# A change to a kernel

A Trainium2 kernel in raw Bass. Each change is traced through the code before it is run; then its result is given, and at the end why.

## The inputs

From the reference program:

~~~python
D_MODEL = 1024
BATCH = 1
SEQ = 512
DEPTH = 2
CTX_LEN = 256
GRID_W = 64
D_MIX = D_MODEL
D_CONV = D_MIX // 2
CONV_WIDTH = 31
H_MLSTM = 4
D_MLSTM = D_MIX - D_CONV
HD_MLSTM = D_MLSTM // H_MLSTM
MLSTM_CHUNK = 64
N_GATES = 4
EVEN_IN = 2 * D_CONV + 4 * D_MLSTM + N_GATES * H_MLSTM
D_POOL = D_MIX // 4
POOL_WINDOWS = (2, 4, 8, 16)
POOL_GROUP = D_POOL // len(POOL_WINDOWS)
HEAD_DIM = 128
N_Q_HEADS = (D_MIX - D_POOL) // HEAD_DIM
N_KV_HEADS = 2
Q_PER_KV = N_Q_HEADS // N_KV_HEADS
D_Q = N_Q_HEADS * HEAD_DIM
D_KV = N_KV_HEADS * HEAD_DIM
ODD_IN = D_POOL + D_Q + 2 * D_KV
Q_BLOCK = 128
ROPE_THETA = 10000.0
D_FF = 256 * ((8 * D_MODEL // 3 + 255) // 256)
FFN_CONV_WIDTH = 3
N_EVEN = (DEPTH + 1) // 2
N_ODD = DEPTH // 2
EPS = 1e-6
ADA_STD = 0.5
kernel_name = 'hybrid_conv_mlstm_pool_gqa_dit_block'
~~~

The reference program's inputs, by name, type and shape:

~~~text
x: float32 [1, 512, 1024]
c: float32 [1, 1024]
ctx: float32 [1, 256, 1024]
c_ctx: float32 [1024]
ada_w: float32 [2, 1024, 6144]
ada_b: float32 [2, 6144]
mix_pre_g: float32 [2, 1024]
mix_post_g: float32 [2, 1024]
ffn_pre_g: float32 [2, 1024]
ffn_post_g: float32 [2, 1024]
ffn_w_in: float32 [2, 1024, 5632]
ffn_conv_w: float32 [2, 3, 2816]
ffn_w_out: float32 [2, 2816, 1024]
even_w_in: float32 [1, 1024, 3088]
even_w_out: float32 [1, 1024, 1024]
conv_dw_w: float32 [1, 31, 512]
conv_ln_g: float32 [1, 512]
conv_ln_b: float32 [1, 512]
mlstm_gate_b: float32 [1, 4, 4]
mlstm_norm_g: float32 [1, 512]
odd_w_in: float32 [1, 1024, 1536]
odd_w_out: float32 [1, 1024, 1024]
pool_w: float32 [1, 4, 64, 64]
pool_scale: float32 [1, 256]
q_norm_g: float32 [1, 128]
k_norm_g: float32 [1, 128]
~~~

## The kernel

This version passes the check below. Parts that the changes do not touch are left out, as marked.

~~~python
from collections import namedtuple
from contextlib import ExitStack
import numpy as np
import concourse.bass as bass
from concourse import mybir
F32 = mybir.dt.float32
F32R = mybir.dt.float32r
ALU = mybir.AluOpType
ACT = mybir.ActivationFunctionType
AX = mybir.AxisListType
P = 128
D = 1024
# ... lines 13 to 15 left out
T = LAT + CTX
# ... lines 17 to 36 left out
class Once:
    def __enter__(self):
        return 0
    def __exit__(self, *_):
        return False
class Steps:
    def __init__(self, eng, sem):
        self.eng, self.sem, self.count, self.reg, self.per, self.first = eng, sem, 0, None, 0, 0
    def done(self, ins):
        self.count += 1
        ins.then_inc(self.sem, 1)
        return self.value()
    def value(self):
        return self.count if self.reg is None else self.reg * self.per + self.count
    def wait(self, value=None):
        self.eng.wait_ge(self.sem, self.value() if value is None else value)
    def loop(self, reg, per):
        self.reg, self.per, self.first = reg, per, self.count
# ... lines 55 to 86 left out
OPENING = (0, 1, 2, 4, 5, 3, 6, 7)
EDGES = ("out0", "down02", "out1", "down12")
Chunk = namedtuple("Chunk", "vectors seq per_seq cols per_cols")
FIRST = Chunk((0,), 6, 2, 0, 1), Chunk((1,), 7, 2, 0, 1)
SECOND = Chunk((0,), 14, 0, 3, 0), Chunk((1,), 15, 0, 3, 0)
THIRD = Chunk((0,), 16, 2, 4, 2), Chunk((0,), 17, 2, 5, 2)
FOURTH = Chunk((0,), 22, 0, 10, 0), Chunk((0,), 23, 0, 11, 0)
N_SEQ = 24
EVEN = [Chunk((0, 1), q, 0, 4 + q, 0) for q in range(4)]
TAKEN = {FIRST: 3, SECOND: 9, THIRD: 11, FOURTH: 17}
BESIDE = {"out0": (4, 0, 8), "down00": (12, 0, 10)}
# ... lines 98 to 115 left out
TOUCHES = [[(q, d, t) for q in range(NT) for _, (d, t0, t1) in STEPS[q] for t in range(t0 // P, t1 // P)
# ... lines 117 to 119 left out
ITEMS = [("S", 0, q) for q in range(6)]
ITEMS += [("X", h - 1, 0) if q == "X" else ("S", h, q) for h in range(1, HEADS) for q in (0, 1, 2, 3, 4, 5, "X")]
PAIRS = {"out0": (2, 0, 1, 3), "out1": (1, 2, 0, 3)}
def build(nc, a, out):
    U, G, N_GRANULES = plan()
    TOK = token_stages()
    ctx = ExitStack()
    with ctx:
        used = {}
        def sem(name):
            if name not in used:
                used[name] = ctx.enter_context(nc.semaphore(name))
            return used[name]
        base = (nc.sbuf_base + 31) // 32 * 32
        top = nc.sbuf_usable_end
        at = [base]
        def place(name, shape, dt=F32, offset=None):
            size = int(np.prod(shape[1:])) * (2 if dt == mybir.dt.bfloat16 else 4)
            if offset is None:
                offset = at[0]
                at[0] += (size + 31) // 32 * 32
                assert at[0] <= top, (name, at[0] - top)
            assert offset + size <= top, name
            return nc.alloc_sbuf_tensor_at(name, shape, dt, offset=offset)
        x = place("x", [P, NT, D])
        H0 = at[0]
        h_hi = place("h_hi", [P, KD, T], F32R)
        h_lo = place("h_lo", [P, KD, T], F32R)
        RAW = at[0]
        raw = place("raw", [P, 2, 4, 256])
        W_HI = at[0]
        w_hi = place("w_hi", [P, 4, 4, 256], F32R)
        W_LO = at[0]
        w_lo = place("w_lo", [P, 4, 4, 256], F32R)
        W_EDGE = at[0]
        w_edge = place("w_edge", [P, 2, 4, 256], F32R)
        ident = place("ident", [P, P])
        ones = place("ones", [P, P])
        vec0 = place("vec0", [P, 92])
        vec1 = place("vec1", [P, 84])
        ffn_cw = place("ffn_cw", [P, 2, 66])
        dw_w = place("dw_w", [P, TAPS, 4])
# ... lines 162 to 170 stand in the diff
        ARENA = top // 32 * 32 - A0
        assert ARENA >= 84000, ARENA
        qkov = place("qkov", [P, 16, T], offset=A0)
        negM = place("negM", [P, 2, 2, T], offset=A0 + 8 * T * 4)
        sig_b = place("sig_b", [P, 4, T], offset=A0 + 8 * T * 4)
        v_tok = place("v_tok", [P, NT, HEADS, VW], offset=A0 + 49152)
        EP0 = A0 + 49152 + 12384
        probs_012 = place("probs_012", [P, 3, LAT], offset=EP0)
        rows = place("rows", [P, 6, T], offset=A0 + 49152)
        ln_sq = [place(f"ln_sq{t}", [P, T], offset=ADA + 8192 + 3072 * t if t < 2 else A0 + 30720 + 3072 * (t - 2))
                 for t in range(4)]
        U0 = EP0 + 6144
        conv_u = place("conv_u", [P, 5, U_LEN], offset=U0)
        ln_root = place("ln_root", [P, T], offset=ADA + 2048)
        probs_3 = place("probs_3", [P, LAT], offset=U0 + 4 * U_LEN * 4)
        probs = [probs_012[:, 0, :], probs_012[:, 1, :], probs_012[:, 2, :], probs_3[:, :]]
        h_rev = place("h_rev", [P, NT, P], offset=A0 + 4 * T * 4)
        conv_e = place("conv_e", [P, U_LEN], offset=W_EDGE + 1024)
        conv_t = [conv_u[:, 0, :], conv_e[:, :], conv_u[:, 1, :], conv_u[:, 2, :]]
        h_tok = place("h_tok", [P, NT, P], offset=(U0 + 3 * U_LEN * 4 + 31) // 32 * 32)
        merged = [place(f"merged{hd}", [P, T], offset=H0 + (KD + 4 + hd) * T * 4) for hd in range(HEADS)]
        sq_junk = place("sq_junk", [P, NT, P], offset=W_EDGE + 1024 + (U_LEN * 4 + 31) // 32 * 32)
        gcols = place("gcols", [P, 4, NT, 8], offset=W_EDGE)
        den = place("den", [P, 2, 4, 3], offset=W_EDGE + 768)
        hss = place("hss", [P, 2, NT], offset=W_EDGE + 896)
        ada_s = place("ada_s", [P, 2, 2, 512], offset=A0 + 24576)
        hid_hi = place("hid_hi", [P, 8, T], F32R, offset=A0)
# ... lines 198 to 242 left out
        acc = ctx.enter_context(nc.psum_tensor("acc", [P, 2, 2, 2 * 512], F32))
# ... lines 244 to 251 left out
        unit_done = sem("unit_done")
        set_free = [sem("set0_free"), sem("set1_free")]
        ada_full = [sem(f"ada_full{q}") for q in range(4)]
        ada_used, ada_out = sem("ada_used"), sem("ada_out")
# ... lines 256 to 263 left out
        def psum_free(eng, u, i=0):
            eng.wait_ge(set_free[u % 2], u // 2 + 1 + i)
        def psum_full(eng, u, i=0):
            eng.wait_ge(unit_done, u + 1 + 2 * i)
        def psum_read(eng, u, i=0):
            eng.wait_ge(set_free[u % 2], u // 2 + 2 + i)
# ... lines 270 to 311 left out
        def tile_taken(eng, name, a, j):
            t = TOK[name]
            if a and j == t.nt - 1:
                psum_read(eng, U[name])
# ... lines 316 to 329 left out
        vectors = [(l, src[l].rearrange("(r p) -> r p", p=P)) for l in range(2)
                   for src in [a["ada_b"]] + [a[g] for g in gains]]
        vectors += [(0, a[g][0].rearrange("(r p) -> r p", p=P)) for g in ("conv_ln_g", "conv_ln_b", "mlstm_norm_g")]
        vectors += [(1, a[g][0].rearrange("(r p) -> r p", p=P)) for g in ("pool_scale", "q_norm_g", "k_norm_g")]
        vectors += [(2 + l, a["ffn_conv_w"][l].rearrange("w (j p) -> (w j) p", p=P)) for l in range(2)]
        vectors += [(4, a["conv_dw_w"][0].rearrange("w (j p) -> (w j) p", p=P))]
        assert len(vectors) == N_VECTORS
        def load_vectors(eng, first, end):
            for q in range(first, end):
                block_, src = vectors[q]
                r = sum(v.shape[0] for b, v in vectors[:q] if b == block_)
# ... lines 341 to 345 left out
        def load_unit(sp, n, w, col, i=0):
            for part in range(2):
                load(sp, n + part, w[:, 4 * part:4 * part + 4, bass.ds(col, 256)], i)
# ... lines 349 to 355 left out
        def load_ada(sp, seq, l, cols, i=0, per=0):
            for part in range(4):
                sp.wait_ge(ada_used, 4 * seq + part + 1 + 4 * per * i)
                sp.dma_start(ada_w[:, part], w_ada[l][:, 2 * part:2 * part + 2, bass.ds(cols * 512, 512)]
                             ).then_inc(ada_full[part], 16)
        @block.sync
        def _(sp):
            sp.dma_start(ident[:, :], a["identity"]).then_inc(sem("ident_in"), 16)
# ... lines 364 to 426 left out
            def load_beside(name, w, first, order):
                seq, l, cols = BESIDE[name]
                for what, k in order:
                    if what == "k":
                        load_token(sp, name, w, first, k)
                    else:
                        load_ada(sp, seq + k, l, cols + k)
# ... lines 434 to 442 left out
            for l in range(2):
# ... lines 444 to 465 left out
                def load_up(g, off, j, i=0):
                    load_unit(sp, G[f"up{l}{g}"] + 4 * off + 2 * j, w_ffn_in[l],
                              i * 256 + ((firsts[g] + 2 * off) * P + j * D_FF), i=i)
                def up_and_chunk(g, off, j, chunk, i):
                    load_ada(sp, chunk.seq, 1, chunk.per_cols * i + chunk.cols, i, chunk.per_seq)
                    load_up(g, off + 1, j, i)
                ahead = False
                for g, off, count, chunks in SEGMENTS[l]:
                    first, name, w = firsts[g], f"down{l}{g}", w_ffn_out[l]
                    if chunks:
                        if not ahead:
                            for j in range(2):
                                load_up(g, off, j)
                        if count > 1:
                            with turns(sp, count - 1) as i:
                                for j in range(2):
                                    up_and_chunk(g, off, j, chunks[j], i)
                        last = off + count == FFN_GROUPS[g] // 2
                        i = count - 1
                        for j, c in enumerate(chunks):
                            load_ada(sp, c.seq, 1, c.per_cols * i + c.cols, i, c.per_seq)
# ... lines 487 to 489 left out
                            else:
                                load_up(g, off + count, j)
                    elif ahead:
                        with turns(sp, count - 1) as i:
                            for j in range(2):
                                load_up(g, off + 1, j, i)
                    else:
                        with turns(sp, count) as i:
                            for j in range(2):
                                load_up(g, off, j, i)
                    ahead = bool(chunks)
                    if off + count < FFN_GROUPS[g] // 2:
                        continue
                    begun = 4 if chunks else 0
                    ahead = False
                    if not l and g == 2:
                        sp.wait_ge(ada_used, 4 + 4 * N_SEQ)
                        sp.wait_ge(gates_set, 2)
                        gate_rows(2, 0, 5, 2)
                        sp.wait_ge(gates_out, 64)
                        gates_everywhere(2, gates[1], 2)
                    if name in BESIDE:
                        load_beside(name, w, first, (("c", 0), ("k", 4), ("k", 5), ("c", 1), ("k", 6), ("k", 7)))
                    else:
                        for k in range(begun, FFN_GROUPS[g]):
                            load_token(sp, name, w, first, k)
                    if not l and g == 2:
                        sp.wait_ge(gates_set, 3)
                        gate_rows(4, 1, 2, 1)
                        gate_rows(5, 1, 5, 1)
                        sp.wait_ge(gates_out, 96)
            for j in range(NL - 1):
                sp.wait_ge(x_new, TOK["down12"].chain + j + 1)
                sp.dma_start(out[0, j * P:(j + 1) * P], x[:, j, :]).then_inc(sem("out_done"), 16)
            sp.wait_ge(sem("last_half"), 1)
            sp.dma_start(out[0, LAT - P:LAT, 0:512], x[:, NL - 1, 0:512]).then_inc(sem("out_done"), 16)
# ... lines 526 to 533 stand in the diff
                    last = nc.tensor.matmul(acc[:, u % 2, 0, at_:at_ + 1], of[e][:, q * P:(q + 1) * P], ones[:, 0:1],
                                            start=True, stop=True)
            return last
        def beside_columns(pe, name, e):
            pe.wait_ge(ada_used, 4 * (BESIDE[name][0] + e) + 8)
            if name == "out0":
                pe.wait_ge(sem("merged_ready"), HEADS)
            for q in range(4):
                for x_ in range(2):
                    at_ = 8 * e + 2 * q + x_
                    last = nc.tensor.matmul(bank(1 - U[name] % 2, 1, 0)[:, at_:at_ + 1],
                                            sums_beside[name][e][x_][:, q * P:(q + 1) * P],
                                            ones[:, 0:1], start=True, stop=True)
            last.then_inc(cols_used, 1)
        def product(pe, u, n, rhs, ready, segs=SEGS[T], i=0, ada=None, of=None, halves=(0, 1), amid=None):
            s = u % 2
            psum_free(pe, u, i)
            for part in range(2):
                slot = (n + part) % 4
                pe.wait_ge(low, n + part + 5 + 4 * i)
                for kk in range(4):
                    k = 4 * part + kk
                    ready(k)
                    for m in halves:
                        c = slice(m * P, (m + 1) * P)
                        for q, (w, x_) in enumerate(((w_hi, rhs[0]), (w_hi, rhs[1]), (w_lo, rhs[0]))):
                            for t0, t1 in segs:
                                last = nc.tensor.matmul(acc[:, s, m, t0:t1], w[:, slot, kk, c], x_[:, k, t0:t1],
# ... lines 562 to 564 left out
            if ada:
                last = ada_columns(pe, u, i, ada, of or sums_of)
# ... lines 567 to 589 left out
        def turn(pe, name, j):
# ... lines 591 to 595 left out
            for k in range(KD):
                last = nc.tensor.transpose(turned_bank(name, j, k), xn[j % 2][:, k * P:(k + 1) * P], ident[:, :])
# ... lines 598 to 623 left out
        def token_products(pe, name, lhs, ready, freed=None, amid=None, begun=False):
# ... lines 625 to 628 left out
            for a in range(2):
# ... lines 630 to 654 left out
                for g in range(1 if begun and not a else 0, half):
# ... lines 656 to 658 left out
                    for j in range(nt):
                        if not g and not a and j == 4 or not g and a and not j:
                            if freed:
                                freed()
                            else:
                                psum_read(pe, d - 1)
# ... lines 665 to 678 left out
        def _(pe):
            def always(k):
                pass
            def transpose(dst, src, rows_=P):
                return nc.tensor.transpose(dst, src, ident[0:rows_, 0:rows_])
            def kept_busy(count):
                for _ in range(count):
# ... lines 686 to 753 left out
            for j in range(4):
                product(pe, U["conv"] + j, G["conv"] + 2 * j, h, always if j else first_ready,
                        ada=EVEN[j - 1] if j in (1, 2) else None, of=sums_even[j - 1] if j in (1, 2) else None)
            product(pe, U["gate"], G["gate"], h, always, halves=(0,))
            for j in range(7):
                product(pe, U["qkov"] + j, G["qkov"] + 2 * j, h, always, ada=EVEN[2] if j == 5 else None, of=sums_even[0])
# ... lines 760 to 804 left out
            for z, (kind, hd, q) in enumerate(ITEMS):
# ... lines 806 to 808 left out
                if z >= 2:
                    was, of, q_ = ITEMS[z - 2]
                    if was == "S":
                        pe.wait_ge(sem("p_ready"), 16 * of + STEPS[q_][-1][0] + 1)
                    else:
                        pe.wait_ge(sem("merged_ready"), of + 1)
# ... lines 815 to 854 left out
            def ffn(l, edge, tokens):
                segs, nt = SEGS[tokens], tokens // P
                for g, off, count, chunks in SEGMENTS[l]:
                    if not off:
                        if g:
                            pe.wait_ge(tile_free, TOK[f"down{l}{g - 1}"].tiles + nt + 2)
                        else:
# ... lines 862 to 865 left out
                            off, count = off + 1, count - 1
                    u, n = U[f"up{l}{g}"] + 2 * off, G[f"up{l}{g}"] + 4 * off
                    if count:
                        with turns(pe, count) as i:
                            for j in range(2):
                                product(pe, u + j, n + 2 * j, h, always, segs=segs, i=i, ada=chunks[j] if chunks else None, of=sums_of[j:])
                    if off + count == FFN_GROUPS[g] // 2:
# ... lines 873 to 998 left out
        def _(act):
            sa = Steps(act, sem("act_step"))
            mods_flat = mods[:, :, :, :, :].rearrange("p l c k s -> p l (c k) s")
# ... lines 1002 to 1010 left out
            def take_ada(l, u, c, i=0):
                bias = (vec0, vec1)[l]
                nv = len(c.vectors)
                for q in range(4):
                    t = 4 * c.cols + q + 4 * c.per_cols * i
                    at_ = 1008 + nv * q
                    dst = mods_flat[:, l, bass.ds(t, 1), :] if nv == 2 else mods_flat[:, l, bass.ds(t, 1), c.vectors[0]]
                    src = acc[:, u % 2, 0, at_:at_ + nv]
                    last = nc.scalar.activation(dst, src.unsqueeze(1) if nv == 2 else src, ACT.Identity, bias=bias[:, bass.ds(t, 1)])
                last.then_inc(ada_out, 1)
            def x_squares(j, q, dst):
# ... lines 1022 to 1026 left out
                nc.scalar.activation(xroot[:, 0, j:j + 1], xsq[:, j:j + 1], ACT.Sqrt, bias=eps[:, 0:1]).then_inc(x_root, 1)
# ... lines 1028 to 1059 left out
            def edge(name, l, comp):
# ... lines 1061 to 1074 left out
                for j in range(nt):
# ... lines 1076 to 1080 left out
                    if not on and j == nt - 1:
# ... lines 1082 to 1088 left out
                        nc.scalar.activation(yroot[:, 0, j:j + 1], xsq[:, NT - 1:NT], ACT.Sqrt, bias=ysq[:, j, 0:1]).then_inc(y_root, 1)
# ... lines 1090 to 1092 left out
                    nc.scalar.activation(yroot[:, 0, j:j + 1], ysq[:, j, 1:2], ACT.Sqrt, bias=ysq[:, j, 0:1]).then_inc(y_root, 1)
# ... lines 1094 to 1120 left out
            psum_full(act, U["cond"])
            nc.scalar.activation(cond[:, :, :].rearrange("p k s -> p s k"),
                                 acc[:, U["cond"] % 2, 0, 0:2 * KD].rearrange("p (s k) -> p s k", s=2), ACT.Silu
                                 ).then_inc(set_free[U["cond"] % 2], 1)
            act.wait_ge(sem("eps_set"), 1)
            nc.scalar.activation(mark[:, 5:6], eps[:, 0:1], ACT.Sqrt)
            def turned_token(j):
# ... lines 1128 to 1130 left out
                else:
                    psum_full(act, u)
                nc.scalar.activation(xT[:, :, j * P:(j + 1) * P], acc[:, u % 2, j % 2, :].rearrange("p (k t) -> p k t", k=KD),
                                     ACT.Copy).then_inc(xt_taken if j < NT - 1 else set_free[u % 2], 1)
            def take_vectors():
                psum_full(act, U["vec"])
                for dst, col, n in ((vec0[:, :], 0, 92), (vec1[:, :], 92, 84), (ffn_cw[:, 0, :], 176, 66),
                                    (ffn_cw[:, 1, :], 242, 66), (dw_w[:, :, :].rearrange("p w j -> p (w j)"), 308, 124)):
                    last = nc.scalar.activation(dst, acc[:, U["vec"] % 2, 0, 512 + col:512 + col + n], ACT.Copy)
                last.then_inc(set_free[U["vec"] % 2], 1)
# ... lines 1141 to 1162 left out
            psum_read(act, U["xt"])
# ... lines 1164 to 1173 left out
            for i in range(2):
                u, n = U["conv"] + 2 * i, G["conv"] + 4 * i
                psum_full(act, u)
                if i:
                    take_ada(0, u, EVEN[1])
                nc.scalar.activation(sig_b[:, 2 * i:2 * i + 2, :], acc[:, u % 2, :, 0:T], ACT.Sigmoid
                                     ).then_inc(set_free[u % 2], 1)
                unit_high(n + 4)
                u, n = u + 1, n + 2
                psum_full(act, u)
                if not i:
                    take_ada(0, u, EVEN[0])
# ... lines 1186 to 1188 left out
                last.then_inc(set_free[u % 2], 1)
                unit_high(n + 4)
            u = U["gate"]
            psum_full(act, u)
            act.wait_ge(sem("gate_b_in"), 64)
            nc.scalar.activation(rows[0:8, 2, :], acc[32:40, u % 2, 0, 0:T], ACT.Copy)
            nc.scalar.activation(rows[0:8, 0, :], acc[0:8, u % 2, 0, 0:T], ACT.Identity, bias=gate_b[0:8, 0:1]
                                 ).then_inc(set_free[u % 2], 1)
            unit_high(G["gate"] + 4)
            psum_read(act, u)
            sa.done(nc.scalar.activation(rows[0:8, 1, :], rows[0:8, 0, :], ACT.Abs))
            sa.wait()
            sa.done(nc.scalar.activation(rows[0:8, 1, :], rows[0:8, 1, :], ACT.Exp, scale=-1.0))
            sa.wait()
            nc.scalar.activation(rows[0:8, 1, :], rows[0:8, 1, :], ACT.Ln, bias=1.0).then_inc(sem("gate_log"), 1)
            for j in range(7):
# ... lines 1205 to 1207 left out
                psum_full(act, u)
                if j == 5:
                    take_ada(0, u, EVEN[2])
                nc.scalar.activation(qkov[:, 2 * j:2 * j + 2, :], acc[:, u % 2, :, 0:T], ACT.Sigmoid if j == 6 else ACT.Copy
                                     ).then_inc(set_free[u % 2], 1)
# ... lines 1213 to 1218 left out
            for half in range(2):
                for j in range(3 * half, 3 * half + 3):
                    if j % 3 < 2:
                        act.wait_ge(sem("v_turned"), 2 * half + j % 3 + 1)
                    else:
                        psum_full(act, u + half)
                    last = nc.scalar.activation(v_tok[:, j, :, 0:HD], v_bank(j).rearrange("p (h d) -> p h d", h=HEADS), ACT.Copy)
                last.then_inc(set_free[(u + half) % 2], 1)
# ... lines 1227 to 1239 left out
            psum_read(act, U["turned"])
# ... lines 1241 to 1251 left out
            psum_full(act, u)
            nc.scalar.activation(qkov[:, 14:16, :], acc[:, u % 2, :, 0:T], ACT.Sigmoid).then_inc(set_free[u % 2], 1)
# ... lines 1254 to 1267 left out
            def conv_high(t):
                sa.wait()
# ... lines 1270 to 1301 left out
                        if hd < HEADS - 1:
                            exps(hd + 1, 0, 0, 2)
                        else:
                            conv_silu(0)
                        act.wait_ge(sem("den_read"), hd + 1)
                        nc.scalar.activation(h_rev[:, :, :].rearrange("p (b c) t -> p b c t", b=2), head_sums_of(1), ACT.Copy
                                             ).then_inc(sem("sums_taken_rev"), 1)
                        if hd == HEADS - 1:
                            head_out(hd - 1)
            conv_high(0)
            conv_high(1)
            head_squares(HEADS - 1)
            head_root(HEADS - 1)
            conv_silu(2)
            conv_high(2)
            conv_high(3)
            granule_used(act, "out0", 0)
            take_high(G["out0"] + 4)
            head_out(HEADS - 1)
            def ffn(l, tokens):
                segs = SEGS[tokens]
                first_pair = FT // 2 * l
                act.wait_ge(sem("pads_zero"), l + 1)
                for g, off, count, chunks in SEGMENTS[l]:
                    with turns(act, count) as i:
                        u, n, pair = U[f"up{l}{g}"] + 2 * off, G[f"up{l}{g}"] + 4 * off, first_pair + sum(FFN_GROUPS[:g]) // 2 + off
                        if n in early:
# ... lines 1329 to 1339 stand in the diff
                        u, n = u + 1, n + 2
# ... lines 1341 to 1349 stand in the diff
                        unit_high(n + 4, i)
                    if off + count < FFN_GROUPS[g] // 2:
                        continue
                    name = f"down{l}{g}"
                    if g == len(FFN_GROUPS) - 1:
                        edge(name, 1, 0)
                    else:
                        for a in range(2):
                            token_part(name, a)
            edge("out0", 0, 3)
            ffn(0, T)
            def square_heads(first_tile, end_tile):
                for m in range(first_tile, end_tile):
                    if m >= 2:
                        act.wait_ge(sem("asq_used"), m - 1)
                    src, tokens = (inb[:, 2 + m, :], LAT) if m < N_Q else (kT[:, m - N_Q, :], T)
                    nc.scalar.activation(asq[:, m % 2, 0:tokens], src, ACT.Square).then_inc(sem("asq_ready"), 1)
            for j in range(4):
                u, n = U["in1"] + j, G["in1"] + 2 * j
                psum_full(act, u)
                for m in range(2):
                    last = nc.scalar.activation(inb[:, 2 * j + m, :], bank(u % 2, m, 0), ACT.Copy)
                last.then_inc(set_free[u % 2], 1)
                if j == 1:
                    act.wait_ge(sem("rotw_in"), 16)
                    for q in range(2):
                        nc.scalar.activation(rotw[:, 1 + q, :], rotw[:, 0, :], ACT.Copy, scale=vec1[:, 82 + q:83 + q]
                                             ).then_inc(sem("rotw_ready"), 1)
                if j:
                    psum_read(act, u)
# ... lines 1380 to 1389 left out
            psum_full(act, u)
            nc.scalar.activation(kT[:, :, :], acc[:, u % 2, :, 0:T], ACT.Copy).then_inc(set_free[u % 2], 1)
            psum_read(act, u)
# ... lines 1393 to 1404 left out
            def head_high(hd):
                if hd < N_Q - 1:
                    act.wait_ge(sem("pv_done"), NL * (hd + 1))
                else:
                    psum_full(act, U["att"] + 1)
                c = (hd % 2) * 512
                nc.scalar.activation(h_hi[:, 2 + hd, 0:LAT], acc[:, 1, 1, c:c + 512], ACT.Copy).then_inc(sem("o_high"), 1)
            for n in range(N_Q * NL):
# ... lines 1413 to 1418 left out
                if n == 0:
                    psum_full(act, u)
                    nc.scalar.activation(v1[:, 4:6, :], acc[:, u % 2, 1, 0:512].rearrange("p (j c) -> p j c", c=256), ACT.Copy
                                         ).then_inc(set_free[u % 2], 1)
# ... lines 1423 to 1431 left out
        def _(dve):
            sd = Steps(dve, sem("dve_step"))
            mods_flat = mods[:, :, :, :, :].rearrange("p l c k s -> p l (c k) s")
            def vt(out_, in0, in1, op):
                return nc.vector.tensor_tensor(out_, in0, in1, op)
            def ada_sums(c, of, i=0, first=0, end=KD):
                seq, nv = c.seq, len(c.vectors)
                def used(k):
                    return 4 * seq + 5 + k // 2 + 4 * c.per_seq * i
                for k in range(first, end):
                    if k % 2 == 0:
                        dve.wait_ge(ada_full[k // 2], 16 * (seq + 1) + 16 * c.per_seq * i)
                    for e, x_ in enumerate(c.vectors):
                        w, scale = ada_w[:, k // 2, k % 2, :], cond[:, k, x_:x_ + 1]
                        if not k:
                            ins = nc.vector.tensor_scalar(of[e], w, scale, None, ALU.mult)
                        else:
                            if k % 2 == 0:
                                dve.wait_ge(ada_used, used(k - 1))
                            else:
                                sd.wait(sd.value() - (nv - 1))
                            ins = nc.vector.scalar_tensor_tensor(of[e], w, scale, of[e], ALU.mult, ALU.add)
# ... lines 1454 to 1465 left out
            def gain_scale(l, comp, col, streams=2):
                for s in range(streams):
                    last = nc.vector.scalar_tensor_tensor(mods[:, l, comp, :, s], mods[:, l, comp, :, s], 1.0,
                                                          (vec1 if l else vec0)[:, col:col + KD], ALU.add, ALU.mult)
                return last
            def gain_gate(l, comp, col, streams=2):
                for s in range(streams):
                    last = vt(mods[:, l, comp, :, s], mods[:, l, comp, :, s], (vec1 if l else vec0)[:, col:col + KD], ALU.mult)
                return last
            def x_normed(j, q):
                dve.wait_ge(x_root, q + 1)
                sd.done(nc.vector.reciprocal(xroot[:, 1, j:j + 1], xroot[:, 0, j:j + 1]))
                sd.wait()
                nc.vector.tensor_scalar(xn[j % 2][:, :], x[:, j, :], xroot[:, 1, j:j + 1], None, ALU.mult).then_inc(xn_ready, 1)
            def tile_half(name, j, l, comp):
# ... lines 1481 to 1485 left out
                for k in range(4):
                    last = nc.vector.tensor_scalar(tb[j % 2][:, k, :], turned_bank(name, j, k), mods[:, l, comp + 1, k, s_:s_ + 1],
                                                   mods[:, l, comp, k, s_:s_ + 1], ALU.mult, ALU.add)
# ... lines 1489 to 1493 left out
            def summed(name, g, a, j):
# ... lines 1495 to 1502 left out
                elif g:
                    ins = vt(dst, src, dst, ALU.add)
                else:
                    ins = nc.vector.tensor_copy(dst, src)
                if a and j == t.nt - 1:
                    ins.then_inc(set_free[U[name] % 2], 1)
                else:
                    ins.then_inc(tile_free, 1)
            def beside_taken(name):
                seq, l, cols = BESIDE[name]
                of = list(BESIDE).index(name)
                dve.wait_ge(cols_used, 2 * of + 2)
                k = slice(4 * cols, 4 * cols + 8)
                vt(mods_flat[:, l, k, :], bank(1 - U[name] % 2, 1, 0)[:, 0:16].rearrange("p (t s) -> p t s", s=2),
                   (vec1 if l else vec0)[:, k].unsqueeze(2).to_broadcast([P, 8, 2]), ALU.add).then_inc(cols_taken, 1)
                dve.wait_ge(cols_taken, of + 1)
# ... lines 1519 to 1540 left out
            def edge(name, l, comp, rows_in):
# ... lines 1542 to 1568 left out
                nc.vector.tensor_scalar(ysq[:, 0:nt, 0], ysq[:, 0:nt, 0], EPS, None, ALU.add).then_inc(y_eps, 1)
# ... lines 1570 to 1572 left out
                def added(j):
# ... lines 1574 to 1579 left out
                    sd.done(nc.vector.reciprocal(yroot[:, 1, j:j + 1], yroot[:, 0, j:j + 1]))
                    sd.wait()
                    if mixer:
                        nc.vector.scalar_tensor_tensor(x[:, j, :], y[:, j, :], yroot[:, 1, j:j + 1], x[:, j, :], ALU.mult, ALU.add
                                                       ).then_inc(x_new, 1)
                        return
                    for half_, of in ((0, y[:, j, 0:512]), (1, ada_d[:, :])):
                        x_ = x[:, j, 512 * half_:512 * half_ + 512]
                        ins = nc.vector.scalar_tensor_tensor(x_, of, yroot[:, 1, j:j + 1], x_, ALU.mult, ALU.add)
                    ins.then_inc(x_new, 1)
                def last_added(j):
                    q = t.chain + j
                    dve.wait_ge(x_new, q)
                    for c in range(2):
# ... lines 1594 to 1598 left out
                        vt(y[:, j, k], last_bank(c)[:, 0:256], y[:, j, k], ALU.add).then_inc(sem("quarter_summed"), 1)
                        dve.wait_ge(sem("quarter_summed"), c + 1)
                        if c:
                            dve.wait_ge(sem("quarter_square"), 1)
                            nc.vector.tensor_tensor(ysq[:, j, 0:1], ysq[:, j, 0:1], ysq[:, j, 1:2], ALU.add
# ... lines 1604 to 1606 left out
                    sd.done(nc.vector.reciprocal(yroot[:, 1, j:j + 1], yroot[:, 0, j:j + 1]))
                    sd.wait()
                    for half_, of in ((0, y[:, j, 0:512]), (1, ada_d[:, :])):
                        x_ = x[:, j, 512 * half_:512 * half_ + 512]
                        nc.vector.scalar_tensor_tensor(x_, of, yroot[:, 1, j:j + 1], x_, ALU.mult, ALU.add
# ... lines 1612 to 1669 left out
            nc.vector.memset(mark[:, 0:1], 0.0).then_inc(set_free[0], 1)
            nc.vector.memset(mark[:, 1:2], 0.0).then_inc(set_free[1], 1)
            nc.vector.memset(mark[:, 11:12], 0.0).then_inc(sem("ffn_conv"), 1)
            def ada_1_sums(e):
                o = 2 + e
                dve.wait_ge(ada0_in[o], 16)
                for k in range(KD):
                    for x_ in range(2):
                        w, scale, of = ada_0[:, OPENING.index(o) % 6, k, :], cond[:, k, x_:x_ + 1], ada_p1[:, x_, e, :]
                        if not k:
                            ins = nc.vector.tensor_scalar(of, w, scale, None, ALU.mult)
                        else:
                            sd.wait(sd.value() - 1)
                            ins = nc.vector.scalar_tensor_tensor(of, w, scale, of, ALU.mult, ALU.add)
# ... lines 1684 to 1687 left out
            def first_mods(p):
                u = U["ada"]
                k = slice(2 * p, 2 * p + 2)
                if p == 3:
                    psum_full(dve, u)
# ... lines 1693 to 1698 left out
                ins = vt(mods[:, 0, 0:2, k, :], sums, bias, ALU.add)
                if p == 3:
                    ins.then_inc(set_free[u % 2], 1)
                    psum_read(dve, u)
                else:
                    sd.done(ins)
                    sd.wait()
                nc.vector.scalar_tensor_tensor(mods[:, 0, 1, k, :], mods[:, 0, 1, k, :], 1.0,
                                               vec0[:, 48 + 2 * p:50 + 2 * p].unsqueeze(2).to_broadcast([P, 2, 2]),
                                               ALU.add, ALU.mult).then_inc(mods0, 1)
                dve.wait_ge(mods0, p + 1)
                for kk in (2 * p, 2 * p + 1):
                    for s, (t0, t1) in enumerate(SEGS[T]):
                        last = nc.vector.tensor_scalar(h_32[kk][:, t0:t1], xT[:, kk, t0:t1], mods[:, 0, 1, kk, s:s + 1],
                                                       mods[:, 0, 0, kk, s:s + 1], ALU.mult, ALU.add)
# ... lines 1714 to 1723 left out
            psum_read(dve, U["cond"])
            ada_1_sums(0)
            psum_read(dve, U["vec"])
            psum_read(dve, U["xt"])
# ... lines 1728 to 1745 left out
            def conv_pair(t, lows):
                dve.wait_ge(sem("sig_used"), t // 2 + 1)
                sd.wait()
                for w in range(TAPS):
# ... lines 1750 to 1753 left out
                    for t_ in (t, t + 1):
# ... lines 1755 to 1758 left out
                        else:
                            sd.wait(sd.value() - 1)
                            sd.done(nc.vector.scalar_tensor_tensor(dst, src, tap, dst, ALU.mult, ALU.add))
                sd.wait()
# ... lines 1763 to 1765 left out
            psum_read(dve, U["conv"] + 1)
            gate_inputs(0)
            conv_pair(0, {0: 6, 9: 8, 15: 10, 21: 12, 28: 14})
            psum_read(dve, U["conv"] + 3)
# ... lines 1770 to 1774 left out
            sd.wait()
            def scan(dst, src, op, other):
                sd.done(nc.vector.tensor_tensor_scan(dst[0][:, con], src[0][:, con], src[0][:, con], 0.0, op, other))
                back = sd.done(nc.vector.tensor_tensor_scan(dst[1][:, ::-1], src[1][:, ::-1], src[1][:, ::-1], 0.0, op, other))
                sd.wait(back)
                sd.done(nc.vector.tensor_tensor_scan(dst[0][:, lat], src[0][:, lat], src[0][:, lat],
                                                     dst[0][:, T - 1:T], op, other))
                sd.wait()
            scan((r8[3], r8[4]), (r8[0], r8[0]), ALU.add, ALU.bypass)
            b_i = gate_b[0:8, 1:2]
            sd.done(nc.vector.scalar_tensor_tensor(r8[5], r8[2], b_i, r8[3], ALU.add, ALU.subtract))
            sd.done(nc.vector.scalar_tensor_tensor(r8[0], r8[2], b_i, r8[4], ALU.add, ALU.subtract))
            sd.wait()
            scan((r8[1], r8[2]), (r8[5], r8[0]), ALU.max, ALU.bypass)
            sd.done(vt(r8[3], r8[3], r8[1], ALU.add))
            sd.done(vt(r8[4], r8[4], r8[2], ALU.add))
            sd.wait()
# ... lines 1792 to 1795 left out
            nc.vector.tensor_copy(mark[:, 2:3], ident[:, 0:1]).then_inc(sem("conv_done"), 1)
# ... lines 1797 to 1799 left out
            for t in range(4):
                for (t0, t1), c in conv_segs:
                    x_ = conv_t[t][:, c:c + t1 - t0]
                    last = nc.vector.scalar_tensor_tensor(x_, acc[:, 1, 0, t0:t1], -1.0 / 512, x_, ALU.mult, ALU.add)
                last.then_inc(sem("conv_centred"), 1)
            for t in range(1, 4):
                sd.wait()
                dve.wait_ge(sem("ln_sq_ready"), t + 1)
                ins = vt(ln_sq[0][:, :], ln_sq[0][:, :], ln_sq[t][:, :], ALU.add)
# ... lines 1809 to 1816 left out
            def conv_normed(t):
                sd.wait()
# ... lines 1819 to 1847 left out
            def forward_sums(hd):
                dve.wait_ge(sem("p_used"), 16 * (hd + 1))
                if hd == HEADS - 1:
                    dve.wait_ge(sem("last_columns"), 1)
                    dve.wait_ge(ada_out, 3)
                    sd.done(vt(mods_flat[:, 0, 28:32, :], acc[:, 0, 1, 944:952].rearrange("p (t s) -> p t s", s=2),
                               vec0[:, 28:32].unsqueeze(2).to_broadcast([P, 4, 2]), ALU.add))
# ... lines 1855 to 1859 left out
                sd.wait()
# ... lines 1861 to 1863 left out
                sd.wait()
                sd.done(nc.vector.reciprocal(den[:, 1], den[:, 1]))
                sd.wait()
# ... lines 1867 to 1871 left out
            def reverse_sums(hd):
                dve.wait_ge(sem("sums_taken_rev"), hd + 1)
                dve.wait_ge(sem("sums_taken_fwd"), hd + 1)
                for t in range(NT):
                    last = nc.vector.scalar_tensor_tensor(h_tok[:, t, :], h_rev[:, t, :], w_[:, 6 + t:7 + t], h_tok[:, t, :],
                                                          ALU.mult, ALU.add)
                last.then_inc(sem("h_summed"), 1)
            def head_inverse(hd):
                dve.wait_ge(sem("hss_ready"), hd + 1)
                sd.done(nc.vector.tensor_scalar(hss[:, 1, :], hss[:, 0, :], 1.0 / HD, EPS, ALU.mult, ALU.add))
                sd.wait()
# ... lines 1883 to 1894 left out
            for z, (kind, hd, q) in enumerate(ITEMS):
                dve.wait_ge(sem("slot_full"), z + 1)
                if kind == "X":
# ... lines 1898 to 1918 left out
                if q == 5 and not hd:
                    head_end(z, hd)
            last = HEADS - 1
            gain_gate(0, 2, 56).then_inc(gates_set, 1)
            reverse_sums(last)
            conv_low(0)
            conv_low(1)
            head_low(last - 1)
            head_inverse(last)
            ada_sums(beside[0], sums_e[0], first=2, end=4)
            head_normed(last)
            ada_sums(beside[0], sums_e[0], first=4, end=6)
            conv_low(2)
            conv_low(3)
            take_low(G["out0"] + 4)
            ada_sums(beside[0], sums_e[0], first=6)
            psum_full(dve, U["mlstm"] + 1)
            for m in range(2):
                c = slice(m * T // 2, (m + 1) * T // 2)
                ins = nc.vector.scalar_tensor_tensor(merged[last][:, c], bank(0, m, 0)[:, 0:T // 2], vec0[:, 88 + last:89 + last],
                                                     qkov[:, 12 + last, c], ALU.mult, ALU.mult)
            ins.then_inc(sem("merged_ready"), 1)
            ada_sums(beside[1], sums_e[1], end=2)
            head_low(last)
            take_low(G["out0"] + 5)
            nc.vector.tensor_copy(mark[:, 3:4], ident[:, 0:1]).then_inc(set_free[0], 1)
            nc.vector.tensor_copy(mark[:, 4:5], ident[:, 0:1]).then_inc(set_free[1], 1)
# ... lines 1946 to 1951 stand in the diff
                    last = nc.vector.memset(gpad[:, :, c:c + 1], 0.0)
                last.then_inc(sem("pads_zero"), 1)
# ... lines 1954 to 1960 stand in the diff
                            for e in range(2):
# ... lines 1962 to 1968 stand in the diff
                                if w:
                                    sd.wait(sd.value() - 1)
                                for (t0, t1), c0 in segs:
                                    src = gpad[:, m, c0 - 1 + w:c0 - 1 + w + t1 - t0]
                                    dst = hid[:, bass.ds(2 * i + (2 * off + m), 1), t0:t1]
                                    if w:
                                        ins = nc.vector.scalar_tensor_tensor(dst, src, c, dst, ALU.mult, ALU.add)
                                    else:
                                        ins = nc.vector.tensor_scalar(dst, src, c, None, ALU.mult)
                                if w == 2 and m:
                                    ins.then_inc(sem("ffn_conv"), 1)
                                else:
                                    sd.done(ins)
                        if n not in early:
                            take_low(n + 4, i)
# ... lines 1984 to 1992 stand in the diff
                        dve.wait_ge(sem("hid_high"), pair + 1 + i)
                        vt(hid_lo[:, k, 0:tokens], hid_, hid_hi[:, k, 0:tokens].bitcast(F32), ALU.subtract
                           ).then_inc(sem("hid_ready"), 1)
# ... lines 1996 to 2001 stand in the diff
                        gain_gate(1, 5, 72, 1).then_inc(gates_set, 1)
                    if off + count == FFN_GROUPS[g] // 2 and g < 2:
                        for a in range(2):
                            token_part(f"down{l}{g}", g, a)
            edge("out0", 0, 3, 32)
            ffn(0, T)
            edge("down02", 1, 0, 64)
            n, own, other = G["in1"], U["in1"] % 2, 1 - U["in1"] % 2
            dve.wait_ge(h_tile, 2 * NT)
            sd.done(nc.vector.memset(pu[:, :, :], 0.0))
            sd.wait()
            psum_read(dve, U["in1"])
            sd.done(nc.vector.tensor_copy(pu[:, :, 8:8 + LAT], inb[:, 0:2, :]))
            sd.wait()
            sd.done(vt(ps2[:, :, 1:PW], pu[:, :, 0:PW - 1], pu[:, :, 1:PW], ALU.add))
            sd.wait()
            sd.done(vt(ps4[:, :, 2:PW - 1], ps2[:, :, 1:PW - 2], ps2[:, :, 3:PW], ALU.add))
            unit_low(n + 6)
            c8 = slice(8, 8 + LAT)
            def head_means(pairs, src, cols):
                dve.wait_ge(sem("asq_used"), 2 * pairs)
                nc.vector.tensor_scalar(acol[:, cols], src[:, 0:cols.stop - cols.start], 1.0 / HD, EPS, ALU.mult, ALU.add
                                        ).then_inc(sem("sums_taken"), 1)
            def rotary(v, s_, m):
                dve.wait_ge(sem("rot_full"), v + 1)
                if not m and v:
                    sd.wait()
                x_ = inb[:, 2 + 2 * v + m, :] if v < 3 else kT[:, m, 0:LAT]
                g = vec1[:, 82 + v // 3:83 + v // 3]
# ... lines 2031 to 2038 left out
                sd.wait()
                sd.done(vt(x_, x_, rt1[:, m, :], ALU.add))
# ... lines 2041 to 2045 left out
            sd.wait()
            sd.done(vt(ps2[0:64, 0, c8], ps2[0:64, 0, c8], icnt[0:64, 0, :], ALU.mult))
            sd.done(vt(ps2[64:128, 0, c8], ps4[64:128, 0, c8], icnt[64:128, 0, :], ALU.mult))
            sd.done(vt(ps2[:, 1, 4:PW - 3], ps4[:, 1, 2:PW - 5], ps4[:, 1, 6:PW - 1], ALU.add))
# ... lines 2050 to 2053 left out
            sd.wait()
            sd.done(vt(ps4[:, 1, c8], ps2[:, 1, 4:4 + LAT], ps2[:, 1, 12:12 + LAT], ALU.add))
            sd.wait()
            sd.done(vt(ps4[64:128, 1, c8], ps4[64:128, 1, c8], icnt[64:128, 1, :], ALU.mult))
            sd.done(vt(ps4[0:64, 1, c8], ps2[0:64, 1, c8], icnt[0:64, 1, :], ALU.mult))
            sd.wait()
# ... lines 2060 to 2065 left out
            for m in range(2):
                last = nc.vector.tensor_scalar(ps2[:, m, 0:LAT], bank(own, m, 0), vec1[:, 80 + m:81 + m], None, ALU.mult)
# ... lines 2068 to 2073 left out
            for m in range(2):
                c = NL * N_Q + NT * m
                vt(adiag[:, m, :].rearrange("p (j t) -> p j t", t=P), ident[:, :].unsqueeze(1).to_broadcast([P, NT, P]),
# ... lines 2077 to 2079 left out
            sd.done(nc.vector.tensor_scalar(kT[:, :, LAT:T], kT[:, :, LAT:T], vec1[:, 83:84], None, ALU.mult))
            sd.done(nc.vector.tensor_scalar(acol[:, 0:NL * N_Q], acol[:, 0:NL * N_Q], scale, None, ALU.mult))
            unit_low(n + 12)
            sd.wait()
# ... lines 2084 to 2090 left out
            for n in range(N_Q * NL + 1):
                if n < N_Q * NL:
                    dve.wait_ge(sem("score_full"), n + 1)
                    sd.done(nc.vector.reduce_max(arow[:, n, 0:1], acc[:, 0, n % 2, 0:T], AX.X))
                    sd.wait()
# ... lines 2096 to 2102 left out
                if n < N_Q * NL:
                    dve.wait_ge(sem("score_exp"), n + 1)
                    sd.done(nc.vector.reciprocal(arow[:, n, 3:4], arow[:, n, 2:3]))
                    sd.wait()
# ... lines 2107 to 2115 left out
            nc.vector.tensor_copy(mark[:, 7:8], ident[:, 0:1]).then_inc(set_free[0], 1)
            nc.vector.tensor_copy(mark[:, 8:9], ident[:, 0:1]).then_inc(set_free[1], 1)
# ... lines 2118 to 2121 left out
        def _(pool):
# ... lines 2123 to 2174 left out
~~~

## The check

Each version is built for the chip and then run in the instruction-level simulator with its race detector on. The run must end, and the outputs must be finite and agree with the reference within bounds. A version can fail by a data race, a semaphore race, a deadlock, NaN or inf, wrong values, a read of memory that it has not written, or a refusal by the build. The simulator fills memory that was never written with NaN and refuses most reads of bytes that still belong to an earlier tile. The race detector takes semaphore waits and drains, with what follows from them, as order. Queue order serves between TensorE's matmuls and transposes, except in the row-tile case below; on another engine it does not order a compute instruction's write after an earlier compute instruction's read, whatever the distance. It also counts as data races, when nothing orders them, two engines on one PSUM bank and 32-partition quadrant, reads included; two matmuls from different row tiles of one tiling mode into one bank and quadrant; and two Pool instructions in which different Q7 cores both read or both write the same 16 partitions, the cores being counted from each operand's start partition. A wait on an engine's compute instruction covers its earlier compute instructions. Most reads of SBUF or PSUM bytes last written under another tensor's name are refused, padding included.

## Change 1, to the kernel above

~~~diff
--- before.py
+++ after.py
@@ -162,9 +162,11 @@
         mods = place("mods", [P, 2, 6, KD, 2])
         cond = place("cond", [P, KD, 2])
         small = place("small", [P, 72])
-        st, yroot, xroot = (small[:, 12 * q:12 * q + 12].rearrange("p (q j) -> p q j", q=2) for q in range(3))
+        summed_of = [small[:, 4 * e:4 * e + 4] for e in range(2)]
+        _, yroot, xroot = (small[:, 12 * q:12 * q + 12].rearrange("p (q j) -> p q j", q=2) for q in range(3))
         ysq = small[:, 36:48].rearrange("p (j q) -> p j q", q=2)
         xsq, eps, gate_b, mark = small[:, 48:54], small[:, 54:55], small[:, 55:57], small[:, 57:72]
+        at[0] += (W_HI - at[0]) % 4096
         ADA = at[0]
         ada_w = place("ada_w", [P, 4, 2, 512])
         A0 = at[0]
@@ -526,8 +528,14 @@
             sp.wait_ge(x_new, TOK["down12"].chain + NL)
             sp.dma_start(out[0, LAT - P:LAT, 512:1024], x[:, NL - 1, 512:1024]).then_inc(sem("out_done"), 16)
             sp.wait_ge(sem("out_done"), 16 * (NL + 1))
+        def turned_sums(u):
+            return acc[:, u % 2, :, T:T + 2 * P].rearrange("p m (q c) -> p m q c", c=P)
         def ada_columns(pe, u, i, c, of):
             pe.wait_ge(ada_used, 4 * c.seq + 8 + 4 * c.per_seq * i)
+            if len(c.vectors) == 1:
+                for q in range(4):
+                    last = nc.tensor.transpose(turned_sums(u)[:, q // 2, q % 2, :], of[0][:, q * P:(q + 1) * P], ident[:, :])
+                return last
             for q in range(4):
                 for e in range(len(c.vectors)):
                     at_ = 1008 + len(c.vectors) * q + e
@@ -1329,11 +1337,9 @@
                             take_high(n + 4)
                         psum_full(act, u, i)
                         act.wait_ge(sem("ffn_conv"), pair + 1 + i)
-                        if chunks:
-                            take_ada(1, u, chunks[0], i)
                         for (t0, t1), c in zip(segs, (G_LAT, G_CTX)):
                             last = nc.scalar.activation(gpad[:, :, c:c + t1 - t0], acc[:, u % 2, :, t0:t1], ACT.Copy)
-                        last.then_inc(set_free[u % 2], 1)
+                        last.then_inc(sem("gate_taken") if chunks else set_free[u % 2], 1)
                         if n not in early:
                             take_high(n + 4, i)
                         take_high(n + 5, i)
@@ -1341,9 +1347,6 @@
                         act.wait_ge(sem("ffn_conv"), pair + 2 + i)
                         k = bass.ds(2 * i + 2 * off, 2)
                         nc.scalar.activation(hid[:, k, 0:tokens], hid[:, k, 0:tokens], ACT.Silu).then_inc(sem("ffn_silu"), 1)
-                        if chunks:
-                            psum_full(act, u, i)
-                            take_ada(1, u, chunks[1], i)
                         psum_read(act, u, i)
                         nc.scalar.activation(hid_hi[:, k, 0:tokens], hid[:, k, 0:tokens], ACT.Copy
                                              ).then_inc(sem("hid_high"), 1)
@@ -1946,6 +1949,12 @@
             ada_sums(beside[1], sums_e[1], first=2)
             take_low(G["out0"] + 6)
             beside_taken("out0")
+            def blocks_summed(u, c, e, i):
+                psum_full(dve, u, i)
+                sd.done(nc.vector.reduce_sum(summed_of[e].rearrange("p (m q) -> p m q", m=2), turned_sums(u), AX.X))
+            def chunk_biased(c, e, i):
+                t = bass.ds(4 * c.per_cols * i + 4 * c.cols, 4)
+                return vt(mods_flat[:, 1, t, c.vectors[0]], summed_of[e], vec1[:, t], ALU.add)
             def ffn(l, tokens):
                 segs = tuple(zip(SEGS[tokens], (G_LAT, G_CTX)))
                 for c in (0, LAT + 1, T + 2):
@@ -1954,7 +1963,7 @@
                 for g, off, count, chunks in SEGMENTS[l]:
                     tile, pair = sum(FFN_GROUPS[:g]) + 2 * off, FT // 2 * l + sum(FFN_GROUPS[:g]) // 2 + off
                     with turns(dve, count) as i:
-                        sd.loop(i, 5 + 4 * len(chunks or ()))
+                        sd.loop(i, 16 if chunks else 5)
                         u, n = U[f"up{l}{g}"] + 2 * off, G[f"up{l}{g}"] + 4 * off
                         if chunks:
                             dve.wait_ge(unit_done, u + 2 * i)
@@ -1962,7 +1971,13 @@
                                 ada_sums(chunks[e], sums_of[e:], i)
                         if n in early:
                             take_low(n + 4)
-                        psum_read(dve, u, i)
+                        if chunks:
+                            dve.wait_ge(sem("gate_taken"), (TAKEN[chunks] - 3) // 2 + 1 + i)
+                            blocks_summed(u, chunks[0], 0, i)
+                            sd.wait()
+                            chunk_biased(chunks[0], 0, i).then_inc(set_free[u % 2], 1)
+                        else:
+                            psum_read(dve, u, i)
                         for w in range(3):
                             for m in range(2):
                                 c = ffn_cw[:, l, bass.ds(2 * i + (w * FT + tile + m), 1)]
@@ -1984,9 +1999,11 @@
                         take_low(n + 5, i)
                         u, n = u + 1, n + 2
                         psum_full(dve, u, i)
+                        if chunks:
+                            blocks_summed(u, chunks[1], 1, i)
+                            sd.wait()
+                            sd.done(chunk_biased(chunks[1], 1, i))
                         dve.wait_ge(sem("ffn_silu"), pair + 1 + i)
-                        if chunks:
-                            dve.wait_ge(ada_out, TAKEN[chunks] + 2 + 2 * i)
                         k = bass.ds(2 * i + 2 * off, 2)
                         hid_ = hid[:, k, 0:tokens]
                         vt(hid_, hid_, acc[:, u % 2, :, 0:tokens], ALU.mult).then_inc(set_free[u % 2], 1)
@@ -1996,6 +2013,8 @@
                         unit_low(n + 4, i)
                         sd.end(count)
                     if chunks is FOURTH:
+                        psum_read(dve, U["up02"] + 2 * off)
+                        sd.wait()
                         gain_scale(1, 1, 48)
                         gain_scale(1, 4, 64, 1)
                         gain_gate(1, 2, 56, 1)
~~~

### Trace

1. The hunks, in order.
- Placement: `st` becomes `_`. `summed_of[e]` is `small[:, 0:4]` and `small[:, 4:8]`. `at[0]` is padded so that `ADA` matches `W_HI` modulo 4096.
- PE: `turned_sums(u)` views columns 768:1024 of both halves of a set. `ada_columns` with one vector does four transposes instead of four column matmuls.
- ACT: both `take_ada(1, ...)` calls go. The gate copy increments `gate_taken` when there are chunks, otherwise `set_free`.
- DVE: `blocks_summed` and `chunk_biased` are new.
- DVE loop: the per-trip step count is 16 or 5. The gate unit waits on `gate_taken`, sums, biases and increments `set_free`. The second unit sums and biases too, before the product. The `ada_out` wait goes.
- After FOURTH: `psum_read` and `sd.wait()`.

2. Space, with T = 768, NT = 6, KD = 8. Offsets from `base`: x, h_hi and h_lo take 3 × 24576 = 73728, raw 8192, so `W_HI` = 81920. w_hi and w_lo bring 114688, w_edge 122880, ident and ones 123904, vec0 (384) 124288, vec1 (352) 124640, ffn_cw (544) 125184, dw_w (512) 125696, mods 126464, cond 126528, small 126816. The pad is (81920 − 126816) mod 4096 = 160 bytes. `ADA` is 126976 and `A0` is 143360. Does `assert ARENA >= 84000` still hold? With a top at 224 KiB, 229376 − 143360 = 86016 minus `base`, a slack of 2016. With the top at 208 KiB the earlier version would already have failed. `base` is not printed, so a small risk remains; 160 bytes would have to consume all its slack.

3. `small[:, 0:8]` was in the `st` window. Does anything printed still use `st`? None does; `yroot`, `xroot` and `ysq` begin at 12, 24 and 36. The first write of `summed_of` is the reduce itself, under the name `small`.

4. Transposes. `acc` is [P, 2, 2, 1024], so each (set, m) spans two banks, and columns 768:1024 are the upper half of the second bank. The product writes only up to t1 = 768. For q = 0..3 the targets are (m, q%2) = (0,0), (0,1), (1,0), (1,1): each 128 columns, 512 in all, and every column later reduced is written. Could a transpose disturb the product in the same bank? `if ada: last = ada_columns(...)` comes after the accumulation loop; the Trainium skill's PSUM page says that such flags clear bits and not data, so finished sums stay. The next product into this set starts its own groups.

5. Shapes. Transposed block q holds at [p, r] the value `of[0][r, 128q + p]`. Summing over r gives the column sum for t = 4·cols + q, formerly found with `ones`. The reduce input is [P, 2, 2, 128] in PSUM, its output [P, 2, 2] in SBUF. `chunk_biased` has operands [P, 4] at partition 0, both inputs in SBUF. FIRST has vectors (0,) and (1,), and `c.vectors[0]` selects the stream as `take_ada` did. For FIRST cols advance 0, 1, 2; for THIRD 4, 6, 8 and 5, 7, 9; for FOURTH 10 and 11.

6. `gate_taken`. ACT adds one per chunk trip. The wait is `(TAKEN[chunks] - 3) // 2 + 1 + i`: FIRST 1, 2, 3; SECOND (9−3)//2+1 = 4; THIRD 5, 6, 7; FOURTH 8. The trip counts follow from TAKEN's differences of 6, 2, 6. Each wait asks for exactly that trip's increment.

7. Gate unit order. ACT waits `psum_full`, copies into `gpad`, then increments `gate_taken`. DVE waits, reduces, waits on its own step, and the bias add increments `set_free[u % 2]`. Does ACT still read that set when DVE reads it? The wait is on the copy, which covers the earlier copy too. `gpad` reads in the convolution follow the same wait. PE's next write to this set needs `set_free`, issued after the reduce has completed and after ACT's reads. PE meanwhile writes the other set.

8. Can `set_free` be met by the wrong engine's increment, now that ACT and DVE both serve gate units? Unit u is written only after `psum_free` saw the increment for u−2, and DVE increments only after `unit_done` for u. The increments are therefore a chain, whoever makes them.

9. Second unit. `psum_full(dve, u, i)` precedes the reduce, and ACT does not touch that set. The later `vt(hid_, hid_, acc...)` carries `set_free` and comes after `sd.wait()` on the reduce. ACT's removed `psum_full` is implied by its remaining `psum_read`, which needs the DVE product.

10. Step count. Convolution: six operations, the last going to `ffn_conv`, so 5. `ada_sums`: four odd k per chunk, so 8. New: two reduces and the second bias, 3. Total 16, matching `sd.loop(i, 16 if chunks else 5)`. On trip 0, 1 or 2 the waits name 16i + count.

11. Queue order does not cover DVE's reuse of `summed_of`. Trip i+1's reduce overwrites what trip i's bias add read. For e = 0, the convolution's `sd.wait(sd.value() - 1)` waits on an instruction issued after that bias add. For e = 1, the next trip's `ada_sums` and convolution waits name steps later than its `sd.done`. Both are ordered.

12. `sums_of`: PE's transposes read it, and DVE's next rewrite waits `dve.wait_ge(unit_done, u + 2 * i)`, which is the previous trip's second unit. `unit_done` stands on `last`, now the last transpose; its line is left out, but `last` is returned as before.

13. Deadlock? ACT's gate copy needs unit u and the previous pair's `ffn_conv`. PE's unit u needs `ada_used`, which DVE raises before its `gate_taken` wait. PE's u+2 needs the bias add, which needs only the copy and the reduce. No cycle appears.

14. After FOURTH, gains rewrite `mods`. Its count is one (cols 10 and 11, per_cols 0), so `psum_read(dve, U["up02"] + 2 * off)` with i = 0 names the right first unit. `sd.wait()` covers the second bias and all earlier DVE writes.

15. Remaining waits on `ada_out`: `forward_sums` asks for 3, and EVEN[0], EVEN[1], EVEN[2] still supply three. No printed wait asks for more; others could be in omitted lines.

16. The riskiest new access is DVE's reduce in banks that ACT has just read; it is closed by `dve.wait_ge(sem("gate_taken"), ...)`. No fault follows from the printed lines. What remains is the small unknown in the arena assertion and in omitted uses of `st` or `ada_out`. The forecast is that the version passes.

Verdict before the run: it passes the check (chance of passing: 85 in 100).

### Result

The version passed the check. It also gave the right result on a Trainium2 chip.

## Why change 1 passed

A near version failed with a data race:

~~~text
PsumBankConflict: PSUM bank conflict (core 0): DVE READ(acc) and the earlier Activation READ(acc) both use PSUM bank 1, partitions 0-31, and nothing orders them: the earlier instruction is Activation instruction #331 and engine DVE is only synchronized with Activation instructions through #329.
Prior Instruction I-8708 : ACT Activation out=[dt.float32@gpad_94_set+514:[[1544, 128], [772, 2], [1, 256]]] in=[dt.float32@acc_set+512:[[4096, 128], [1024, 2], [1, 256]], 0, 1, 0] func=ActivationFunctionType.Copy  update:S[gate_taken]++1
[cut]
~~~

From that version to this one:

~~~diff
--- before.py
+++ after.py
@@ -1973,6 +1973,6 @@
                             take_low(n + 4)
                         if chunks:
+                            dve.wait_ge(sem("gate_taken"), (TAKEN[chunks] - 3) // 2 + 1 + i)
                             blocks_summed(u, chunks[0], 0, i)
-                            dve.wait_ge(sem("gate_taken"), (TAKEN[chunks] - 3) // 2 + 1 + i)
                             sd.wait()
                             chunk_biased(chunks[0], 0, i).then_inc(set_free[u % 2], 1)
~~~

The easiest place to break is PSUM sharing in the gate unit. ACT's second copy reads columns 512:768 of both halves of the set, and DVE's reduce reads 768:1024. The columns are disjoint, but each half's second bank holds both ranges. `psum_full(dve, u, i)` orders the reduce after TensorE only. What orders it after ACT is `dve.wait_ge(sem("gate_taken"), (TAKEN[chunks] - 3) // 2 + 1 + i)`, placed before `blocks_summed`. `gate_taken` rises on the later copy, and that covers the earlier one.

In the near version the wait followed `blocks_summed`. Its message names ACT instruction #331, the copy at `acc_set+512` that updates `gate_taken`, against a DVE read of bank 1, partitions 0-31, with DVE synchronised only through #329. The DVE line is cut, but it is likely the `reduce_sum`. The moved wait still stood ahead of `chunk_biased` and its `set_free` increment, so only the reduce was exposed.

The rule that two engines may not share a bank and 32-partition quadrant, reads included, is in the check. The Trainium skill's PSUM page reports the same on trn2: a ScalarE read with a VectorE read raised the collision in disjoint columns too, and readers mostly got wrong data. The near version on a chip: not run.

The trace in hindsight. Step 7 decided it, and step 16 named the right access and line. One step is false. Step 10's "four odd k per chunk" is wrong: at odd k the code calls `sd.wait(...)` for the preceding even k, and at even k it waits on `ada_used` for the odd one. So k = 0, 2, 4, 6 count in `sd`, still four per chunk, and 8 + 5 + 3 = 16 stands. The incrementing lines of `ada_sums` are left out, as are `SEGMENTS`, behind step 6's trip counts, and the matmul flags behind step 4. The pass settles the doubts over the arena assertion and over unseen uses of `st` or `ada_out`.

To carry over. When a second engine begins to read a PSUM set that another engine also reads, compare banks and quadrants rather than columns, and check that the wait on the other reader stands before the new read, not merely before the buffer is released.
